# A change to a kernel

A Trainium2 kernel in Tile. Each change is traced through the code before it is run; then its result is given, and at the end why.

## The inputs

From the reference program:

~~~python
D_MODEL = 1024
BATCH = 1
SEQ = 2048
DEPTH = 1
ATTN_HEADS = 8
ATTN_KV_HEADS = 2
ATTN_HEAD_DIM = 64
WINDOW = 128
DN_HEADS = 4
DN_KEY_DIM = 128
DN_VALUE_DIM = 128
CONV_WIDTH = 4
CHUNK = 64
D_FF = 4 * D_MODEL
LN_EPS = 1e-5
RMS_EPS = 1e-6
DEEPNORM_ALPHA = (2 * DEPTH) ** 0.25
DEEPNORM_BETA = (8 * DEPTH) ** -0.25
ATTN_Q_W = ATTN_HEADS * ATTN_HEAD_DIM
ATTN_KV_W = ATTN_KV_HEADS * ATTN_HEAD_DIM
DN_QK_W = DN_HEADS * DN_KEY_DIM
DN_V_W = DN_HEADS * DN_VALUE_DIM
DN_CONV_W = 2 * DN_QK_W + DN_V_W
GATE_W = 2 * D_MODEL
SPLIT_POINTS = (
    ATTN_Q_W,
    ATTN_Q_W + ATTN_KV_W,
    ATTN_Q_W + 2 * ATTN_KV_W,
    ATTN_Q_W + 2 * ATTN_KV_W + DN_CONV_W,
    ATTN_Q_W + 2 * ATTN_KV_W + DN_CONV_W + DN_V_W,
    ATTN_Q_W + 2 * ATTN_KV_W + DN_CONV_W + DN_V_W + DN_HEADS,
    ATTN_Q_W + 2 * ATTN_KV_W + DN_CONV_W + DN_V_W + 2 * DN_HEADS,
)
IN_WIDTH = ATTN_Q_W + 2 * ATTN_KV_W + DN_CONV_W + DN_V_W + 2 * DN_HEADS + GATE_W
_drawn_inputs = setup_inputs
def setup_inputs(seed: int = 0) -> dict:
    key = jax.random.key(seed)
    ks = jax.random.split(key, 16)
    f32 = jnp.float32
    x = jax.random.normal(ks[0], (BATCH, SEQ, D_MODEL), f32)
    w_in = jax.random.normal(ks[1], (DEPTH, D_MODEL, IN_WIDTH), f32) * D_MODEL ** -0.5
    conv_w = jax.random.normal(ks[2], (DEPTH, CONV_WIDTH, DN_CONV_W), f32) * CONV_WIDTH ** -0.5
    attn_sinks = jax.random.normal(ks[3], (DEPTH, ATTN_HEADS), f32) * 0.5
    dn_a_log = jnp.log(jax.random.uniform(ks[4], (DEPTH, DN_HEADS), f32, 1.0, 16.0))
    dt = jnp.exp(jax.random.uniform(ks[5], (DEPTH, DN_HEADS), f32, float(np.log(1e-3)), float(np.log(1e-1))))
    dn_dt_bias = dt + jnp.log(-jnp.expm1(-dt))
    dn_norm_w = 1.0 + 0.02 * jax.random.normal(ks[6], (DEPTH, DN_VALUE_DIM), f32)
    w_attn_out = jax.random.normal(ks[7], (DEPTH, ATTN_Q_W, D_MODEL), f32) * ATTN_Q_W ** -0.5
    w_dn_out = jax.random.normal(ks[8], (DEPTH, DN_V_W, D_MODEL), f32) * DN_V_W ** -0.5
    w_out = jax.random.normal(ks[9], (DEPTH, D_MODEL, D_MODEL), f32) * (D_MODEL ** -0.5 * DEEPNORM_BETA)
    ln1_g = 1.0 + 0.02 * jax.random.normal(ks[10], (DEPTH, D_MODEL), f32)
    ln1_b = 0.02 * jax.random.normal(ks[11], (DEPTH, D_MODEL), f32)
    w_up = jax.random.normal(ks[12], (DEPTH, D_MODEL, D_FF), f32) * D_MODEL ** -0.5
    w_down = jax.random.normal(ks[13], (DEPTH, D_FF, D_MODEL), f32) * (D_FF ** -0.5 * DEEPNORM_BETA)
    ln2_g = 1.0 + 0.02 * jax.random.normal(ks[14], (DEPTH, D_MODEL), f32)
    ln2_b = 0.02 * jax.random.normal(ks[15], (DEPTH, D_MODEL), f32)
    return {"x": x, "w_in": w_in, "conv_w": conv_w, "attn_sinks": attn_sinks,
            "dn_a_log": dn_a_log, "dn_dt_bias": dn_dt_bias, "dn_norm_w": dn_norm_w,
            "w_attn_out": w_attn_out, "w_dn_out": w_dn_out, "w_out": w_out,
            "ln1_g": ln1_g, "ln1_b": ln1_b, "w_up": w_up, "w_down": w_down,
            "ln2_g": ln2_g, "ln2_b": ln2_b}
def setup_inputs(seed=0):
    import zlib
    import numpy as np
    out = dict(_drawn_inputs(seed))
    spreads = {}
    factors = {'attn_sinks': 200.0,
     'dn_a_log': 3.529,
     'dn_norm_w': 26.677,
     'ln1_g': 2.793,
     'ln1_b': 2.695,
     'ln2_g': 23.622,
     'ln2_b': 23.582,
     'w_attn_out': 5.894}
    for name, (base, spread) in spreads.items():
        noise = np.random.default_rng([zlib.crc32(name.encode()), seed]).standard_normal(out[name].shape)
        drawn = base * np.exp(spread * noise) if base else spread * noise
        out[name] = __import__('jax').numpy.asarray(drawn.astype(out[name].dtype))
    for name, factor in factors.items():
        out[name] = (out[name] * factor).astype(out[name].dtype)
    return out
~~~

## The kernel

This version passes the check below. Parts that the changes do not touch are left out, as marked.

~~~python
from contextlib import ExitStack, nullcontext
import concourse.bass as bass
import concourse.tile as tile
from concourse import mybir
from concourse._compat import with_exitstack
from concourse.masks import make_identity
F32 = mybir.dt.float32
F32R = mybir.dt.float32r
AF = mybir.ActivationFunctionType
ALU = mybir.AluOpType
PSUM = bass.MemoryType.PSUM
DRAM = bass.MemoryType.DRAM
P = 128
T = 2048
D = 1024
NK = D // P
TQ = 512
NQ = T // TQ
DFF = 4096
ALPHA = 2.0 ** 0.25
LN_EPS = 1e-5
EPS = 1e-6
NEG = -1e30
COL_AQ, COL_AK, COL_AV = 0, 512, 640
COL_DN, COL_DZ, COL_DB = 768, 2304, 2816
COL_GA, COL_GB = 2824, 3848
def bc(ap, n):
    return ap.unsqueeze(2).to_broadcast([ap.shape[0], ap.shape[1], n])
def bc_mid(ap, n):
    return ap.unsqueeze(1).to_broadcast([ap.shape[0], n, ap.shape[1]])
def flat(ap):
    return ap.rearrange("p a b -> p (a b)")
@with_exitstack
def hybrid_layer(ctx: ExitStack, tc: tile.TileContext, x, w_in, conv_w, sinks, a_log, dt_bias, norm_w,
                 w_attn, w_dn, w_out, ln1_g, ln1_b, w_up, w_down, ln2_g, ln2_b, out):
    nc = tc.nc
    V, A, G, PE = nc.vector, nc.scalar, nc.gpsimd, nc.tensor
    x = x[0]
    out = out[0]
    w_in, w_attn, w_dn, w_out, w_up, w_down = (w[0] for w in (w_in, w_attn, w_dn, w_out, w_up, w_down))
    uid = [0]
    def new(pool, shape, tag, bufs, dt=F32):
        uid[0] += 1
        name = f"{tag}_{uid[0]}"
        n = 1
        for s_ in shape[1:]:
            n *= s_
        if n < 64 and pool in tiny:
            pool = tiny[pool]
        if pool in offchip or n % 32 == 0:
            return pool.tile(shape, dt, tag=tag, name=name, bufs=bufs)
        t = pool.tile([shape[0], -(-n // 32) * 32], dt, tag=tag, name=name, bufs=bufs)[:, 0:n]
        if len(shape) == 2:
            return t
        names = "abc"[0:len(shape) - 1]
        return t.rearrange(f"p ({' '.join(names)}) -> p {' '.join(names)}", **dict(zip(names, shape[1:])))
    offchip = []
    tiny = {}
    dram = ctx.enter_context(tc.tile_pool(name="dram", bufs=1, space=DRAM))
    offchip.append(dram)
    ya_d = [new(dram, [P, 4, TQ], f"ya{q}", 1) for q in range(NQ)]
    yb_d = [new(dram, [P, 4, TQ], f"yb{q}", 1) for q in range(NQ)]
    tg_d = [new(dram, [P, 2 * NK, TQ], f"tg{q}", 1) for q in range(NQ)]
    x1_d = [new(dram, [P, D], f"x1{t}", 1) for t in range(T // P)]
    def pool(stack, name, **kw):
        p_ = stack.enter_context(tc.tile_pool(name=name, bufs=1, reuse_waits="tile", **kw))
        if kw:
            offchip.append(p_)
        return p_
    wpool = pool(ctx, "wpool")
    xpool = pool(ctx, "xpool")
    const = pool(ctx, "const")
    pj = pool(ctx, "pj", space=PSUM)
    WB = 2
    NG = 5
    H_EVAC, H_CONV, H_GRAM, H_BI = 6, 36, 12, 300
    H_INV, H_R, H_VN, H_ST = 11, 8, 8, 8
    H_S, H_T, H_O, H_A0, H_X = 24, 20, 10, 100, 3
    HP = 600
    BI = V
    ST = nc.gpsimd
    BO = nc.sync
    LO = V
    ident = new(const, [P, P], "ident", 1)
    make_identity(nc, ident)
    ctx.enter_context(tc.manual_schedule(engines={mybir.EngineType.PE}))
    def split(raw, hi, lo, lo_eng=None):
        A.activation(hi, raw, AF.Copy)
        (lo_eng or V).tensor_tensor(lo, raw, hi, ALU.subtract)
    wpools = [wpool]
    turn = [0]
    def raw_tile(shape):
        return new(wpools[turn[0] % len(wpools)], [P] + shape, "w", 3 * WB)
    def weights(src, shape, lo_eng=None, load=None):
        raw = raw_tile(shape)
        wp = wpools[turn[0] % len(wpools)]
        turn[0] += 1
        hi = new(wp, [P] + shape, "w", 3 * WB, F32R)
        lo = new(wp, [P] + shape, "w", 3 * WB, F32R)
        with tc.high_priority(offset=HP):
            if load is None:
                nc.sync.dma_start(raw, src)
            else:
                load(raw)
            split(raw, hi, lo, lo_eng)
        return hi, lo
    def acc_bank(shape=(P, TQ)):
        return new(pj, list(shape), "pj", 2)
    def rows(t0):
        return x[t0:t0 + P, :]
    def product(pp, wh, wl, xh, xl, nk, k0=0):
        n = 0
        for k in range(nk):
            for a, b in ((wh, xh), (wh, xl), (wl, xh)):
                PE.matmul(pp, lhsT=a[:, k0 + k, :], rhs=b[k // 4][:, k % 4, :], start=n == 0, stop=n == 3 * nk - 1)
                n += 1
    with ExitStack() as st:
        sb = pool(st, "a_sb")
        late = pool(st, "a_late")
        tiny[sb] = tiny[late] = pool(st, "a_tiny")
        offchip.append(tiny[sb])
        ps = pool(st, "a_ps", space=PSUM)
# ... lines 123 to 126 left out
        def start(gen, wait=0):
            streams.append([gen, wait])
        def tick():
            for s_ in list(streams):
# ... lines 131 to 141 left out
        def drive(*fills):
            for fill in fills:
                for n in fill:
                    for _ in range(n):
                        tick()
        def drain():
            n = 0
            while streams:
                tick()
                n += 1
                assert n < 100000
        def transpose_x(q, kh, dst):
            xh_ = new(xpool, [P, 4, TQ], "xh", 2, F32R)
            xl_ = new(xpool, [P, 4, TQ], "xl", 2, F32R)
            dst[0].append(xh_)
            dst[1].append(xl_)
            for tp in range(2):
                t = raw_tile([2, 4, P])
                turn[0] += 1
                r0 = q * TQ + tp * 256
                with tc.high_priority(offset=HP):
                    nc.sync.dma_start(t.rearrange("p b k c -> p b (k c)"), x[r0:r0 + 256, kh * 512:kh * 512 + 512].rearrange("(b p) c -> p b c", p=P))
                for b in range(2):
                    tb = 2 * tp + b
                    sl = slice(tb * P, (tb + 1) * P)
                    ps_ = new(ps, [P, 4, P], "d", 4)
                    for k in range(4):
                        PE.transpose(ps_[:, k, :], t[:, b, k, :], ident)
                    A.activation(xh_[:, :, sl], ps_, AF.Copy)
                    V.tensor_tensor(xl_[:, :, sl], ps_, xh_[:, :, sl], ALU.subtract)
                    yield H_X
        def only(*gens):
            for gen in gens:
                for n in gen:
                    yield n
# ... lines 177 to 179 left out
        def load_db():
            nc.sync.dma_start(wdb_raw, w_in[:, COL_DB:COL_DB + 8].rearrange("(k p) c -> p k c", p=P))
            split(wdb_raw, wdb[:, :, 0:8], wdb[:, :, 8:16])
        def decay_half(dbp, xt_, kh):
            for k in range(4 * kh, 4 * kh + 4):
                for n in range(2):
# ... lines 186 to 238 left out
        junk = new(sb, [P, P], "junk", 1)
        for q in range(NQ):
            xh, xl = xn
            done = {}
            def count(key):
                done[key] = done.get(key, 0) + 1
            def reached(key, n):
                return lambda: done.get(key, 0) >= n
            def proj(col, evac, lo_eng=G):
                if q == 0:
                    wh, wl = weights(w_in[:, col:col + P].rearrange("(k p) c -> p k c", p=P), [NK, P], lo_eng)
# ... lines 250 to 267 left out
            def small(tag, bufs=1):
                return new(sb, [P, 4, 4], tag, bufs)
            def bank(shape=(P, 4, P)):
                return new(ps, list(shape), "d", 4)
            def t2(dt=F32):
                return new(sb, [P, 4, P], "t2", 6, dt)
            beta, g, gl, neg = small("beta"), small("g"), small("gl"), small("neg")
# ... lines 275 to 277 left out
            def decay_proj():
                yield from decay_half(dbp0, (xh, xl), 1)
                start(decay(dbp0), 6)
                yield 1
# ... lines 282 to 327 left out
            vsc, bb, eqc = small("vsc"), small("bb"), small("eqc")
            def conv(gi, dst, pp):
                cin = new(sb, [P, 3 + TQ], "cin", 2)
                A.activation(cin[:, 3:], pp, AF.Copy)
# ... lines 332 to 340 left out
                V.scalar_tensor_tensor(dst, r(th), 1.0, r(acc), ALU.add, ALU.mult)
            def token_major(src):
                tp = bank()
                for c in range(4):
# ... lines 345 to 358 left out
                def evac(pp):
                    conv((4, 0)[which] + h, dst, pp)
                    start(later(), H_CONV)
# ... lines 362 to 369 left out
                def evac(pp):
                    vf = new(sb, [P, 4, P], "vf", 1)
                    conv(8 + h, vf, pp)
                    start(later(vf), H_CONV)
# ... lines 374 to 376 left out
            def gram():
# ... lines 378 to 382 left out
                V.tensor_scalar(eqc, ssq, EPS * P, 4 * EPS * EPS * P, ALU.mult, ALU.add)
                def halves(c, hp):
                    src = kq[:, 2 * hp:2 * hp + 2, c, :]
                    hi, lo = (t2(F32R).rearrange("p (h w) t -> p h (w t)", h=2) for _ in range(2))
# ... lines 387 to 569 left out
                def evac(pp):
                    tg = new(late, [P, TQ], "tg", 2)
                    A.activation(tg, pp, AF.Tanh, scale=0.5)
                    ST.dma_start(tg_d[q][:, m, :], tg)
# ... lines 574 to 673 left out
            def matrices():
                yield reached("decay", 1)
                yield from decay_matrices()
# ... lines 677 to 714 left out
            drain()
    wpool2 = pool(ctx, "wpool2")
    xpool2 = pool(ctx, "xpool2")
    wpools[:] = [wpool, wpool2]
    def transpose_x1(s, dst, bank):
        for half in range(2):
            p_ = (xpool2, xpool)[half]
            xh = [new(p_, [P, 4, TQ], "xh", 2, F32R) for _ in range(2)]
            xl = [new(p_, [P, 4, TQ], "xl", 2, F32R) for _ in range(2)]
            dst.append((xh, xl))
            for tb in range(4):
                t = raw_tile([D])
                turn[0] += 1
                with tc.high_priority(offset=HP):
                    nc.sync.dma_start(t, x1_d[s * 8 + half * 4 + tb])
                sl = slice(tb * P, (tb + 1) * P)
                for kh in range(2):
                    ps_ = bank((P, 4, P))
                    for k in range(4):
                        PE.transpose(ps_[:, k, :], t[:, (kh * 4 + k) * P:(kh * 4 + k + 1) * P], ident)
                    A.activation(xh[kh][:, :, sl], ps_, AF.Copy)
                    V.tensor_tensor(xl[kh][:, :, sl], ps_, xh[kh][:, :, sl], ALU.subtract)
                    yield
    def layer_norm(pool, r, gt, bt_, mh, dst, stats=None, halves=False, lend=False):
        if stats is None:
            stats = new(pool, [P, 2, 6], "bn", 2)
            for i in range(2):
                V.bn_stats(stats[:, i, :], r[:, i * 512:(i + 1) * 512])
        mv = new(pool, [P, 2], "mv", 2)
        V.bn_aggr(mv, stats.rearrange("p a b -> p (a b)"))
        rs = new(pool, [P, 1], "rs", 2)
        V.tensor_scalar(rs, mv[:, 1:2], LN_EPS, None, ALU.add)
        G.tensor_tensor(rs, rs, mh, ALU.pow)
        if lend:
            V.scalar_tensor_tensor(r, r, mv[:, 0:1], gt, ALU.subtract, ALU.mult)
            A.activation(r, r, AF.Copy, scale=rs)
            G.tensor_tensor(r, r, bt_, ALU.add)
            return ST.dma_start(dst, r)
        parts = [slice(0, 512), slice(512, 1024)] if halves else [slice(0, D)]
        for c in parts:
            V.scalar_tensor_tensor(r[:, c], r[:, c], mv[:, 0:1], gt[:, c], ALU.subtract, ALU.mult)
        for c in parts:
            V.scalar_tensor_tensor(r[:, c], r[:, c], rs, bt_[:, c], ALU.mult, ALU.add)
            (nc.sync if halves else ST).dma_start(dst[:, c], r[:, c])
    with ExitStack() as st:
        sb = pool(st, "b_sb")
        tiny[sb] = pool(st, "b_tiny")
        offchip.append(tiny[sb])
        ps = pool(st, "b_ps", space=PSUM)
        def prepare(q):
            xp = (xpool2, xpool)[q % 2]
            ys = []
            for src in (ya_d[q], yb_d[q]):
                yh = new(xp, [P, 4, TQ], "xh", 2, F32R)
                yl = new(xp, [P, 4, TQ], "xl", 2, F32R)
                for hf in range(2):
                    yr = new(sb, [P, 2, TQ], "yr", 4)
                    if q == 0:
                        with tc.high_priority(offset=HP):
                            loads.append(nc.sync.dma_start(yr, src[:, 2 * hf:2 * hf + 2, :]))
                    else:
                        G.dma_start(yr, src[:, 2 * hf:2 * hf + 2, :])
                    split(yr, yh[:, 2 * hf:2 * hf + 2, :], yl[:, 2 * hf:2 * hf + 2, :])
                ys.append((yh, yl))
            return ys
        norms = []
        loads = []
        ready = prepare(0)
        gt = new(sb, [P, D], "lng", 1)
        G.dma_start(gt, ln1_g[0].partition_broadcast(P))
        bt_ = new(sb, [P, D], "lnb", 1)
        G.dma_start(bt_, ln1_b[0].partition_broadcast(P))
        mh = new(sb, [P, 1], "mh", 1)
        V.memset(mh, -0.5)
        for q in range(NQ):
            t0 = q * TQ
            ys = ready
            mgh = new(sb, [P, NK, TQ], "mgh", 1, F32R)
            mgl = new(sb, [P, NK, TQ], "mgl", 1, F32R)
            for m in range(NK):
                gates = []
                for i in range(2):
                    th = new(sb, [P, TQ], "tg", 6)
                    G.dma_start(th, tg_d[q][:, i * NK + m, :])
                    gates.append(th)
                if m > 0 and norms:
                    r, dst = norms.pop(0)
                    layer_norm(sb, r, gt, bt_, mh, dst)
                if m == 3 and q + 1 < NQ:
                    ready = prepare(q + 1)
                ms = slice(m * P, (m + 1) * P)
                def load_y(raw):
                    wa = w_attn.rearrange("(j t d) c -> j d t c", j=2, t=4)
                    for j in range(2):
                        nc.sync.dma_start(raw[64 * j:64 * j + 64, 0:4, :], wa[j][:, :, ms])
                    nc.sync.dma_start(raw[:, 4:8, :], w_dn[:, ms].rearrange("(k p) c -> p k c", p=P))
                with (tc.issue_after(loads[-1].ins) if q == 0 and m >= 2 else nullcontext()):
                    wh, wl = weights(None, [NK, P], load=load_y)
                mixed = []
                for i in range(2):
# ... lines 815 to 819 left out
                A.activation(mgh[:, m, :], gates[0], AF.Copy, scale=0.5)
                V.scalar_tensor_tensor(mgl[:, m, :], gates[0], 0.5, mgh[:, m, :], ALU.mult, ALU.subtract)
            xt = []
            steps = transpose_x1(0, xt, acc_bank) if q == NQ - 1 else iter(())
            rt = []
            for tb in range(4):
                r = new(sb, [P, D], "r", 4)
                G.dma_start(r, rows(t0 + tb * P))
                rt.append(r)
            for ch in range(2):
                cs = slice(ch * 512, ch * 512 + 512)
                accs = [new(ps, [P, 512], "b", 6) for _ in range(4)]
                for kk in range(4):
                    src = w_out[kk * 256:kk * 256 + 256, cs].rearrange("(k p) c -> p k c", p=P)
                    wh, wl = weights(src, [2, 512])
                    for tb in range(4):
                        if tb % 2 == 0:
                            next(steps, None)
                        ts_ = slice(tb * P, tb * P + P)
                        for k in range(2):
                            kg = 2 * kk + k
# ... lines 841 to 844 left out
            for tb in range(4):
                norms.append((rt[tb], x1_d[q * 4 + tb]))
        while norms:
            r, dst = norms.pop(0)
            layer_norm(sb, r, gt, bt_, mh, dst)
    with ExitStack() as st:
        sb = pool(st, "c_sb")
        tiny[sb] = pool(st, "c_tiny")
        offchip.append(tiny[sb])
        ps = pool(st, "c_ps", space=PSUM)
        gt = new(sb, [P, D], "lng", 1)
        G.dma_start(gt, ln2_g[0].partition_broadcast(P))
        bt_ = new(sb, [P, D], "lnb", 1)
        G.dma_start(bt_, ln2_b[0].partition_broadcast(P))
        mh = new(sb, [P, 1], "mh", 1)
        V.memset(mh, -0.5)
        TS = 1024
        HC = 512
        for s in range(T // TS):
            acc = []
            for tb in range(8):
                r = new(sb, [P, D], "r", 8)
                with (tc.issue_after(store.ins) if s else nullcontext()):
                    G.dma_start(r, x1_d[s * 8 + tb])
                acc.append(r)
            last = s == T // TS - 1
            for hc in range(DFF // HC):
                hh, hl, relus = {}, {}, []
                for m in range(HC // P):
                    c0 = hc * HC + m * P
                    back = 4
                    with (tc.issue_after(relus[-back].ins) if len(relus) >= back else nullcontext()):
                        wh, wl = weights(w_up[:, c0:c0 + P].rearrange("(k p) c -> p k c", p=P), [NK, P])
                    for half in range(2):
                        pp = acc_bank()
                        product(pp, wh, wl, *xt[half], NK)
                        rl = new(sb, [P, 512], "rl", 2)
                        h_ = new(sb, [P, 512], "hh", 10, F32R)
                        l_ = new(sb, [P, 512], "hl", 10, F32R)
                        with tc.high_priority(offset=200):
                            relus.append(A.activation(rl, pp, AF.Relu))
                            A.activation(h_, rl, AF.Square)
                            V.tensor_tensor(rl, rl, rl, ALU.mult)
                            V.tensor_tensor(l_, rl, h_, ALU.subtract)
                        hh[m, half], hl[m, half] = h_, l_
                xt_next = []
                steps = transpose_x1(s + 1, xt_next, lambda sh: new(ps, list(sh), "dn", 6)) if hc == DFF // HC - 1 and not last else iter(())
                def down(ch, tb, wd):
                    cs = slice(ch * 512, ch * 512 + 512)
                    half, sl = tb // 4, slice((tb % 4) * P, (tb % 4 + 1) * P)
                    pp = new(ps, [P, 512], "dn", 6)
                    n = 0
                    for k in range(4):
                        wh, wl = wd[k // 2]
                        for a, b in ((hh, wh), (hh, wl), (hl, wh)):
                            PE.matmul(pp, lhsT=a[k, half][:, sl], rhs=b[:, k % 2, :], start=n == 0, stop=n == 11)
                            n += 1
                    V.scalar_tensor_tensor(acc[tb][:, cs], acc[tb][:, cs], ALPHA if hc == 0 else 1.0, pp, ALU.mult, ALU.add)
                def down_weights(ch):
                    cs = slice(ch * 512, ch * 512 + 512)
                    r0 = hc * HC
                    return [weights(w_down[r0 + kk * 256:r0 + kk * 256 + 256, cs].rearrange("(k p) c -> p k c", p=P), [2, 512])
                            for kk in range(2)]
                if hc < DFF // HC - 1:
                    for ch in range(2):
                        wd = down_weights(ch)
                        for tb in range(8):
                            down(ch, tb, wd)
                else:
                    wd = [down_weights(0), down_weights(1)]
                    for tb in range(8):
                        stats = new(sb, [P, 2, 6], "bn", 2)
                        for ch in range(2):
                            next(steps, None)
                            down(ch, tb, wd[ch])
                            V.bn_stats(stats[:, ch, :], acc[tb][:, ch * 512:ch * 512 + 512])
                        t0 = s * TS + tb * P
                        store = layer_norm(sb, acc[tb], gt, bt_, mh, out[t0:t0 + P, :], stats, last and tb == 7, not last)
                    xt = xt_next
_INS = ["x", "w_in", "conv_w", "attn_sinks", "dn_a_log", "dn_dt_bias", "dn_norm_w", "w_attn_out", "w_dn_out", "w_out",
        "ln1_g", "ln1_b", "w_up", "w_down", "ln2_g", "ln2_b"]
_OUTS = [((1, 2048, 1024), "float32")]
def kernel(**inputs):
# ... lines 928 to 934 left out
    for name in _INS:
        a = _np.ascontiguousarray(inputs[name])
        arrays[f"in_{name}_dram"] = a
        args.append(nc.dram_tensor(f"in_{name}_dram", a.shape, _mybir.dt.from_np(a.dtype), kind="ExternalInput").ap())
    for i, (shape, dtype) in enumerate(_OUTS):
        dt = _mybir.dt.from_np(_np.dtype(dtype))
        args.append(nc.dram_tensor(f"out_{i}_dram", shape, dt, kind="ExternalOutput").ap())
# ... lines 942 to 947 left out
~~~

## The check

Each version is built for the chip and then run in the instruction-level simulator with its race detector on. The run must end, and the outputs must be finite and agree with the reference within bounds. A version can fail by a data race, a semaphore race, a deadlock, NaN or inf, wrong values, a read of memory that it has not written, or a refusal by the build. The simulator fills memory that was never written with NaN and refuses most reads of bytes that still belong to an earlier tile. Tile gives a tile its slot at its first write; tiles of one tag take their slots in the order in which the code first writes them, while other ready work may be reordered; a deadlock over slots is found when the kernel is built. The race detector takes semaphore waits and drains, with what follows from them, as order. Queue order serves between TensorE's matmuls and transposes, except in the row-tile case below; on another engine it does not order a compute instruction's write after an earlier compute instruction's read, whatever the distance. It also counts as data races, when nothing orders them, two engines on one PSUM bank and 32-partition quadrant, reads included; two matmuls from different row tiles of one tiling mode into one bank and quadrant; and two Pool instructions in which different Q7 cores both read or both write the same 16 partitions, the cores being counted from each operand's start partition. A wait on an engine's compute instruction covers its earlier compute instructions. Most reads of SBUF or PSUM bytes last written under another tensor's name are refused, padding included.

## Change 1, to the kernel above

~~~diff
--- before.py
+++ after.py
@@ -151,8 +151,8 @@
                 n += 1
                 assert n < 100000
         def transpose_x(q, kh, dst):
-            xh_ = new(xpool, [P, 4, TQ], "xh", 2, F32R)
-            xl_ = new(xpool, [P, 4, TQ], "xl", 2, F32R)
+            xp = new(xpool, [P, 2, 4, TQ], f"x{2 + kh}", 1, F32R)
+            xh_, xl_ = xp[:, 0], xp[:, 1]
             dst[0].append(xh_)
             dst[1].append(xl_)
             for tp in range(2):
@@ -715,93 +715,138 @@
             drain()
     wpool2 = pool(ctx, "wpool2")
     xpool2 = pool(ctx, "xpool2")
+    xpool3 = pool(ctx, "xpool3")
+    rpool = pool(ctx, "rpool")
+    lnpool = pool(ctx, "lnpool")
+    lnt = pool(ctx, "lnt")
+    offchip.append(lnt)
     wpools[:] = [wpool, wpool2]
-    def transpose_x1(s, dst, bank):
-        for half in range(2):
-            p_ = (xpool2, xpool)[half]
-            xh = [new(p_, [P, 4, TQ], "xh", 2, F32R) for _ in range(2)]
-            xl = [new(p_, [P, 4, TQ], "xl", 2, F32R) for _ in range(2)]
-            dst.append((xh, xl))
-            for tb in range(4):
-                t = raw_tile([D])
-                turn[0] += 1
-                with tc.high_priority(offset=HP):
-                    nc.sync.dma_start(t, x1_d[s * 8 + half * 4 + tb])
-                sl = slice(tb * P, (tb + 1) * P)
-                for kh in range(2):
-                    ps_ = bank((P, 4, P))
-                    for k in range(4):
-                        PE.transpose(ps_[:, k, :], t[:, (kh * 4 + k) * P:(kh * 4 + k + 1) * P], ident)
-                    A.activation(xh[kh][:, :, sl], ps_, AF.Copy)
-                    V.tensor_tensor(xl[kh][:, :, sl], ps_, xh[kh][:, :, sl], ALU.subtract)
-                    yield
-    def layer_norm(pool, r, gt, bt_, mh, dst, stats=None, halves=False, lend=False):
+    x1t_d = [new(dram, [P, 2, 2, 4, TQ], f"x1t{s}", 1) for s in range(2)]
+    xsum_d = [new(dram, [P, 4, 4 * TQ], f"xsum{s}", 1) for s in range(2)]
+    def slot(dt=F32R):
+        t = new(wpools[turn[0] % 2], [P, 2, TQ], "w", 3 * WB, dt)
+        turn[0] += 1
+        return t
+    def xslot(i, shape=(2, 4, TQ), dt=F32R):
+        p_ = (xpool2, xpool2, xpool, xpool, xpool3, xpool3, xpool3)[i]
+        return new(p_, [P] + list(shape), f"x{i}", 1, dt)
+    def row_tile():
+        return new(rpool, [P, D], "r", 4)
+    def layer_norm(r, gt, bt_, mh, dst, stats=None, halves=False):
         if stats is None:
-            stats = new(pool, [P, 2, 6], "bn", 2)
+            stats = new(lnt, [P, 2, 6], "bn", 2)
             for i in range(2):
                 V.bn_stats(stats[:, i, :], r[:, i * 512:(i + 1) * 512])
-        mv = new(pool, [P, 2], "mv", 2)
+        mv = new(lnt, [P, 2], "mv", 2)
         V.bn_aggr(mv, stats.rearrange("p a b -> p (a b)"))
-        rs = new(pool, [P, 1], "rs", 2)
+        rs = new(lnt, [P, 1], "rs", 2)
         V.tensor_scalar(rs, mv[:, 1:2], LN_EPS, None, ALU.add)
         G.tensor_tensor(rs, rs, mh, ALU.pow)
-        if lend:
-            V.scalar_tensor_tensor(r, r, mv[:, 0:1], gt, ALU.subtract, ALU.mult)
-            A.activation(r, r, AF.Copy, scale=rs)
-            G.tensor_tensor(r, r, bt_, ALU.add)
-            return ST.dma_start(dst, r)
         parts = [slice(0, 512), slice(512, 1024)] if halves else [slice(0, D)]
         for c in parts:
             V.scalar_tensor_tensor(r[:, c], r[:, c], mv[:, 0:1], gt[:, c], ALU.subtract, ALU.mult)
         for c in parts:
             V.scalar_tensor_tensor(r[:, c], r[:, c], rs, bt_[:, c], ALU.mult, ALU.add)
             (nc.sync if halves else ST).dma_start(dst[:, c], r[:, c])
+    def block_sums(t, b11, b12, b21, b22, eng):
+        eng.tensor_tensor(t[:, 0], b12, b11, ALU.subtract)
+        eng.tensor_tensor(t[:, 1], b22, b12, ALU.subtract)
+        eng.tensor_tensor(t[:, 3], b22, t[:, 0], ALU.subtract)
+        eng.tensor_tensor(t[:, 2], b21, t[:, 3], ALU.subtract)
+    def x_sums(s, tile_, n):
+        for c in range(4 * TQ // n):
+            cs = slice(c * n, c * n + n)
+            t = tile_(c)
+            nc.sync.dma_start(t, x1t_d[s].rearrange("p a b k t -> p (a b) (k t)")[:, :, cs])
+            yield
+            block_sums(t, t[:, 0], t[:, 1], t[:, 2], t[:, 3], G)
+            ST.dma_start(xsum_d[s][:, :, cs], t)
+            yield
+    SEVEN = (("A11", "B11", "X"), ("S1", "T1", "Z"), ("S2", "T2", "X"), ("A12", "B21", "Y"),
+             ("S3", "T3", "X"), ("S4", "B22", "Z"), ("A22", "T4", "X"))
+    LEFT = [a for a, _, _ in SEVEN]
+    RIGHT = [b for _, b, _ in SEVEN]
+    HOME = {"B11": 0, "T1": 1, "T2": 2, "T3": 3, "B21": 4, "B22": 5, "T4": 6}
+    SUMS = {"T1": 0, "T3": 1, "T4": 2, "T2": 3}
+    def x_operand(s, name, dst, raws, lo_eng=None):
+        t = xslot(HOME[name])
+        if name in SUMS:
+            src = xsum_d[s][:, SUMS[name], :]
+        else:
+            src = x1t_d[s][:, int(name[1]) - 1, int(name[2]) - 1].rearrange("p k t -> p (k t)")
+        hi, lo = (t[:, i].rearrange("p k t -> p (k t)") for i in range(2))
+        for i, raw in enumerate(raws):
+            cs = slice(i * D, i * D + D)
+            nc.sync.dma_start(raw, src[:, cs])
+            split(raw, hi[:, cs], lo[:, cs], lo_eng)
+        dst[name] = (hi, lo)
+    xops = [{}, {}]
+    norms = []
+    gt = new(lnpool, [P, D], "lng", 1)
+    bt_ = new(lnpool, [P, D], "lnb", 1)
+    mh = new(lnt, [P, 1], "mh", 1)
     with ExitStack() as st:
         sb = pool(st, "b_sb")
-        tiny[sb] = pool(st, "b_tiny")
-        offchip.append(tiny[sb])
         ps = pool(st, "b_ps", space=PSUM)
         def prepare(q):
-            xp = (xpool2, xpool)[q % 2]
             ys = []
-            for src in (ya_d[q], yb_d[q]):
-                yh = new(xp, [P, 4, TQ], "xh", 2, F32R)
-                yl = new(xp, [P, 4, TQ], "xl", 2, F32R)
+            for i, src in enumerate((ya_d[q], yb_d[q])):
+                t = xslot(2 * (q % 2) + i)
+                yh, yl = t[:, 0], t[:, 1]
                 for hf in range(2):
-                    yr = new(sb, [P, 2, TQ], "yr", 4)
+                    hs = slice(2 * hf, 2 * hf + 2)
+                    raw = stage[:, 2 * i + hf]
                     if q == 0:
                         with tc.high_priority(offset=HP):
-                            loads.append(nc.sync.dma_start(yr, src[:, 2 * hf:2 * hf + 2, :]))
+                            loads.append(nc.sync.dma_start(raw, src[:, hs, :]))
                     else:
-                        G.dma_start(yr, src[:, 2 * hf:2 * hf + 2, :])
-                    split(yr, yh[:, 2 * hf:2 * hf + 2, :], yl[:, 2 * hf:2 * hf + 2, :])
+                        G.dma_start(raw, src[:, hs, :])
+                    split(raw, yh[:, hs, :], yl[:, hs, :])
                 ys.append((yh, yl))
             return ys
-        norms = []
+        stage = xslot(5, (4, 2, TQ), F32)
+        turned = []
         loads = []
         ready = prepare(0)
-        gt = new(sb, [P, D], "lng", 1)
         G.dma_start(gt, ln1_g[0].partition_broadcast(P))
-        bt_ = new(sb, [P, D], "lnb", 1)
         G.dma_start(bt_, ln1_b[0].partition_broadcast(P))
-        mh = new(sb, [P, 1], "mh", 1)
         V.memset(mh, -0.5)
+        tgs = xslot(4, (8, TQ), F32)
+        tgn = 0
+        def turn_rows(r, t):
+            s, th, tb = t // 8, t // 4 % 2, t % 4
+            for kh in range(2):
+                ps_ = acc_bank((P, 4, P))
+                for k in range(4):
+                    PE.transpose(ps_[:, k, :], r[:, (kh * 4 + k) * P:(kh * 4 + k + 1) * P], ident)
+                xt = new(sb, [P, 4, P], "xt", 2)
+                A.activation(xt, ps_, AF.Copy)
+                G.dma_start(x1t_d[s][:, kh, th, :, tb * P:tb * P + P], xt)
         for q in range(NQ):
             t0 = q * TQ
             ys = ready
-            mgh = new(sb, [P, NK, TQ], "mgh", 1, F32R)
+            lastq = q == NQ - 1
+            mgh = xslot(6, (NK, TQ))
             mgl = new(sb, [P, NK, TQ], "mgl", 1, F32R)
+            if q == NQ - 1:
+                sums = x_sums(0, lambda c: stage[:, 2 * (c % 2):2 * (c % 2) + 2].rearrange("p a b t -> p (a b) t"), TQ)
             for m in range(NK):
                 gates = []
                 for i in range(2):
-                    th = new(sb, [P, TQ], "tg", 6)
+                    th = tgs[:, tgn % 8, :]
+                    tgn += 1
                     G.dma_start(th, tg_d[q][:, i * NK + m, :])
                     gates.append(th)
                 if m > 0 and norms:
-                    r, dst = norms.pop(0)
-                    layer_norm(sb, r, gt, bt_, mh, dst)
-                if m == 3 and q + 1 < NQ:
+                    r, t = norms.pop(0)
+                    layer_norm(r, gt, bt_, mh, x1_d[t])
+                    turned.append((r, t, m + 2))
+                if turned and turned[0][2] <= m:
+                    turn_rows(*turned.pop(0)[:2])
+                if m == 3 and not lastq:
                     ready = prepare(q + 1)
+                if lastq:
+                    next(sums, None)
                 ms = slice(m * P, (m + 1) * P)
                 def load_y(raw):
                     wa = w_attn.rearrange("(j t d) c -> j d t c", j=2, t=4)
@@ -810,7 +855,6 @@
                     nc.sync.dma_start(raw[:, 4:8, :], w_dn[:, ms].rearrange("(k p) c -> p k c", p=P))
                 with (tc.issue_after(loads[-1].ins) if q == 0 and m >= 2 else nullcontext()):
                     wh, wl = weights(None, [NK, P], load=load_y)
-                mixed = []
                 for i in range(2):
                     yh, yl = ys[i]
                     pp = new(ps, [P, TQ], "b", 6)
@@ -819,11 +863,16 @@
                 V.tensor_tensor(gates[0], gates[0], gates[1], ALU.add)
                 A.activation(mgh[:, m, :], gates[0], AF.Copy, scale=0.5)
                 V.scalar_tensor_tensor(mgl[:, m, :], gates[0], 0.5, mgh[:, m, :], ALU.mult, ALU.subtract)
-            xt = []
-            steps = transpose_x1(0, xt, acc_bank) if q == NQ - 1 else iter(())
+            while turned:
+                turn_rows(*turned.pop(0)[:2])
+            early = iter(("B11", "T1", "T2", "T3", "B21")) if lastq else iter(())
+            ne = 0
+            if lastq:
+                for _ in sums:
+                    pass
             rt = []
             for tb in range(4):
-                r = new(sb, [P, D], "r", 4)
+                r = row_tile()
                 G.dma_start(r, rows(t0 + tb * P))
                 rt.append(r)
             for ch in range(2):
@@ -832,9 +881,11 @@
                 for kk in range(4):
                     src = w_out[kk * 256:kk * 256 + 256, cs].rearrange("(k p) c -> p k c", p=P)
                     wh, wl = weights(src, [2, 512])
+                    name = next(early, None)
+                    if name:
+                        x_operand(0, name, xops[0], [flat(stage[:, 2 * (ne % 2) + i]) for i in range(2)])
+                        ne += 1
                     for tb in range(4):
-                        if tb % 2 == 0:
-                            next(steps, None)
                         ts_ = slice(tb * P, tb * P + P)
                         for k in range(2):
                             kg = 2 * kk + k
@@ -843,84 +894,274 @@
                 for tb in range(4):
                     V.scalar_tensor_tensor(rt[tb][:, cs], rt[tb][:, cs], ALPHA, accs[tb], ALU.mult, ALU.add)
             for tb in range(4):
-                norms.append((rt[tb], x1_d[q * 4 + tb]))
-        while norms:
-            r, dst = norms.pop(0)
-            layer_norm(sb, r, gt, bt_, mh, dst)
+                norms.append((rt[tb], q * 4 + tb))
+    NG = DFF // TQ
+    NP = DFF // 256
+    h_d = [[new(dram, [P, 2, 7, 2, 256], f"h{g}_{s}", 1) for s in range(2)] for g in range(NG)]
+    wsum_d = [new(dram, [P, 4, 2, TQ], f"ws{g}", 1) for g in range(NG)]
+    fps = pool(ctx, "f_ps", space=PSUM)
+    wd = [[[w_down[g * TQ:(g + 1) * TQ, :].rearrange("(k i p) (j c) -> i j p k c", k=2, i=2, j=2)[i, j] for j in range(2)] for i in range(2)]
+          for g in range(NG)]
+    def up_weights(p, dst):
+        r = [slot(F32) for _ in range(2)]
+        for i in range(2):
+            c0 = p * 256 + i * P
+            nc.sync.dma_start(r[i].rearrange("p a (k c) -> p (a k) c", c=P), w_up[:, c0:c0 + P].rearrange("(k p) c -> p k c", p=P))
+        yield
+        a11, a12, a21, a22 = r[0][:, 0, :], r[0][:, 1, :], r[1][:, 0, :], r[1][:, 1, :]
+        s = slot(F32)
+        s3, s1 = s[:, 0, :], s[:, 1, :]
+        def part(name, src):
+            t = slot()
+            dst[name] = (t[:, 0, :], t[:, 1, :])
+            split(src, t[:, 0, :], t[:, 1, :])
+        part("A11", a11)
+        V.tensor_tensor(s1, a21, a22, ALU.add)
+        yield
+        part("S1", s1)
+        V.tensor_tensor(s3, a11, a21, ALU.subtract)
+        yield
+        V.tensor_tensor(a11, s1, a11, ALU.subtract)
+        part("S2", a11)
+        yield
+        part("A12", a12)
+        yield
+        V.tensor_tensor(a12, a12, a11, ALU.subtract)
+        part("S3", s3)
+        yield
+        part("S4", a12)
+        yield
+        part("A22", a22)
+        yield
+    def down_sums():
+        for g in range(NG):
+            for k in range(2):
+                for ch in range(2):
+                    t = row_tile().rearrange("p (n c) -> p n c", n=4)
+                    cs = slice(ch * 256, ch * 256 + 256)
+                    for i in range(2):
+                        for j in range(2):
+                            nc.sync.dma_start(t[:, 2 * i + j, :], wd[g][i][j][:, k, cs])
+                    yield
+                    block_sums(t, t[:, 0], t[:, 1], t[:, 2], t[:, 3], G)
+                    ST.dma_start(wsum_d[g][:, :, k, cs], t)
+                    yield
+    def late_rows(r0):
+        xin = row_tile()
+        nc.sync.dma_start(xin, x1_d[r0])
+        yield
+        xout = row_tile().rearrange("p (h k c) -> p h k c", h=2, k=4)
+        for kh in range(2):
+            ps_ = acc_bank((P, 4, P))
+            for k in range(4):
+                PE.transpose(ps_[:, k, :], xin[:, (kh * 4 + k) * P:(kh * 4 + k + 1) * P], ident)
+            A.activation(xout[:, kh], ps_, AF.Copy)
+            ST.dma_start(x1t_d[1][:, kh, 1, :, r0 % 4 * P:r0 % 4 * P + P], xout[:, kh])
+            yield
+    def hidden(g, tq, dst):
+        s, u = tq // 2, tq % 2
+        for i, name in enumerate(LEFT):
+            if i % 2 == 0:
+                raw = slot(F32)
+                n = min(2, len(LEFT) - i)
+                nc.sync.dma_start(raw[:, 0:n], h_d[g][s][:, u, i:i + n].rearrange("p n k c -> p n (k c)"))
+            t = slot()
+            dst[name] = (t[:, 0, :], t[:, 1, :])
+            split(raw[:, i % 2], t[:, 0, :], t[:, 1, :])
+            yield
+    dx = []
+    dn = [0]
+    def down_operand(g, i, dst, raw):
+        name = RIGHT[i]
+        o = dn[0] % 8
+        dn[0] += 1
+        while len(dx) <= o // 2:
+            dx.append(xslot(len(dx), (2, 2, 2, TQ)))
+        t = dx[o // 2][:, o % 2]
+        if name in SUMS:
+            load = lambda raw: nc.sync.dma_start(raw, wsum_d[g][:, SUMS[name]])
+        else:
+            load = lambda raw: nc.sync.dma_start(raw, wd[g][int(name[1]) - 1][int(name[2]) - 1])
+        load(raw)
+        for k in range(2):
+            split(raw[:, k], t[:, 0, k], t[:, 1, k], G)
+        dst[name] = (t[:, 0], t[:, 1])
+    def side_work():
+        rest = list(norms)
+        for r, t in rest:
+            layer_norm(r, gt, bt_, mh, x1_d[t])
+            for _ in range(4):
+                yield
+        for r, t in rest:
+            yield from late_rows(t)
+        yield
+        yield from x_sums(1, lambda c: row_tile().rearrange("p (n c) -> p n c", n=4), 256)
+        yield from down_sums()
+    bops, hops = {}, {}
     with ExitStack() as st:
-        sb = pool(st, "c_sb")
-        tiny[sb] = pool(st, "c_tiny")
-        offchip.append(tiny[sb])
-        ps = pool(st, "c_ps", space=PSUM)
-        gt = new(sb, [P, D], "lng", 1)
-        G.dma_start(gt, ln2_g[0].partition_broadcast(P))
-        bt_ = new(sb, [P, D], "lnb", 1)
-        G.dma_start(bt_, ln2_b[0].partition_broadcast(P))
-        mh = new(sb, [P, 1], "mh", 1)
-        V.memset(mh, -0.5)
-        TS = 1024
-        HC = 512
-        for s in range(T // TS):
-            acc = []
-            for tb in range(8):
-                r = new(sb, [P, D], "r", 8)
-                with (tc.issue_after(store.ins) if s else nullcontext()):
-                    G.dma_start(r, x1_d[s * 8 + tb])
-                acc.append(r)
-            last = s == T // TS - 1
-            for hc in range(DFF // HC):
-                hh, hl, relus = {}, {}, []
-                for m in range(HC // P):
-                    c0 = hc * HC + m * P
-                    back = 4
-                    with (tc.issue_after(relus[-back].ins) if len(relus) >= back else nullcontext()):
-                        wh, wl = weights(w_up[:, c0:c0 + P].rearrange("(k p) c -> p k c", p=P), [NK, P])
-                    for half in range(2):
-                        pp = acc_bank()
-                        product(pp, wh, wl, *xt[half], NK)
-                        rl = new(sb, [P, 512], "rl", 2)
-                        h_ = new(sb, [P, 512], "hh", 10, F32R)
-                        l_ = new(sb, [P, 512], "hl", 10, F32R)
-                        with tc.high_priority(offset=200):
-                            relus.append(A.activation(rl, pp, AF.Relu))
-                            A.activation(h_, rl, AF.Square)
-                            V.tensor_tensor(rl, rl, rl, ALU.mult)
-                            V.tensor_tensor(l_, rl, h_, ALU.subtract)
-                        hh[m, half], hl[m, half] = h_, l_
-                xt_next = []
-                steps = transpose_x1(s + 1, xt_next, lambda sh: new(ps, list(sh), "dn", 6)) if hc == DFF // HC - 1 and not last else iter(())
-                def down(ch, tb, wd):
-                    cs = slice(ch * 512, ch * 512 + 512)
-                    half, sl = tb // 4, slice((tb % 4) * P, (tb % 4 + 1) * P)
-                    pp = new(ps, [P, 512], "dn", 6)
-                    n = 0
+        sb = pool(st, "u_sb")
+        wops = {}
+        for _ in up_weights(0, wops):
+            pass
+        for name in ("B22", "T4"):
+            x_operand(0, name, xops[0], [flat(slot(F32)) for _ in range(2)])
+        side = side_work()
+        for s in range(2):
+            xo = xops[s]
+            for p in range(NP):
+                wo = wops
+                wops = {}
+                turn_over = s == 0 and p == NP - 1
+                final = s == 1 and p == NP - 1
+                wsteps = hidden(0, 0, hops) if final else up_weights((p + 1) % NP, wops)
+                banks = {b: new(fps, [P, TQ], b, 2) for b in "XYZ"}
+                kept, h = {}, {}
+                g, k2 = p // 2, p % 2
+                def tile_c():
+                    return new(sb, [P, TQ], "c", 11)
+                def keep(name, bank):
+                    kept[name] = tile_c()
+                    A.activation(kept[name], bank, AF.Copy)
+                def out_block(name, bank, other):
+                    c = h[name] = tile_c()
+                    if other is None:
+                        A.activation(c, bank, AF.Relu)
+                    else:
+                        V.tensor_tensor(c, bank, kept[other], ALU.add)
+                        A.activation(c, c, AF.Relu)
+                    A.activation(c, c, AF.Square)
+                def store(name, t):
+                    ST.dma_start(h_d[g][s][:, :, LEFT.index(name), k2, :], t.rearrange("p (u c) -> p u c", u=2))
+                for n, (a, b, bank) in enumerate(SEVEN):
+                    dst = banks[bank]
+                    ah, al = wo[a]
+                    bh, bl = xo[b]
+                    first = n in (0, 1, 3)
                     for k in range(4):
-                        wh, wl = wd[k // 2]
-                        for a, b in ((hh, wh), (hh, wl), (hl, wh)):
-                            PE.matmul(pp, lhsT=a[k, half][:, sl], rhs=b[:, k % 2, :], start=n == 0, stop=n == 11)
-                            n += 1
-                    V.scalar_tensor_tensor(acc[tb][:, cs], acc[tb][:, cs], ALPHA if hc == 0 else 1.0, pp, ALU.mult, ALU.add)
-                def down_weights(ch):
-                    cs = slice(ch * 512, ch * 512 + 512)
-                    r0 = hc * HC
-                    return [weights(w_down[r0 + kk * 256:r0 + kk * 256 + 256, cs].rearrange("(k p) c -> p k c", p=P), [2, 512])
-                            for kk in range(2)]
-                if hc < DFF // HC - 1:
-                    for ch in range(2):
-                        wd = down_weights(ch)
-                        for tb in range(8):
-                            down(ch, tb, wd)
-                else:
-                    wd = [down_weights(0), down_weights(1)]
-                    for tb in range(8):
-                        stats = new(sb, [P, 2, 6], "bn", 2)
-                        for ch in range(2):
-                            next(steps, None)
-                            down(ch, tb, wd[ch])
-                            V.bn_stats(stats[:, ch, :], acc[tb][:, ch * 512:ch * 512 + 512])
-                        t0 = s * TS + tb * P
-                        store = layer_norm(sb, acc[tb], gt, bt_, mh, out[t0:t0 + P, :], stats, last and tb == 7, not last)
-                    xt = xt_next
+                        ks = slice(k * P, k * P + P)
+                        xs = slice(k * TQ, k * TQ + TQ)
+                        for m, (l, r) in enumerate(((ah, bh), (ah, bl), (al, bh))):
+                            PE.matmul(dst, lhsT=l[:, ks], rhs=r[:, xs], start=first and k == 0 and m == 0,
+                                      stop=k == 3 and m == 2, skip_group_check=not first)
+                    if n == 0:
+                        keep("P1", dst)
+                    elif n == 1:
+                        keep("P5", dst)
+                    elif n == 2:
+                        keep("U2", dst)
+                    elif n == 3:
+                        out_block("A11", dst, "P1")
+                        store("A11", h["A11"])
+                    elif n == 4:
+                        out_block("A22", dst, "P5")
+                        store("A22", h["A22"])
+                    elif n == 5:
+                        out_block("A21", dst, "U2")
+                        s1, s2 = tile_c(), tile_c()
+                        V.tensor_tensor(s1, h["A21"], h["A22"], ALU.add)
+                        store("S1", s1)
+                        V.tensor_tensor(h["A21"], h["A11"], h["A21"], ALU.subtract)
+                        store("S3", h["A21"])
+                        V.tensor_tensor(s2, s1, h["A11"], ALU.subtract)
+                        store("S2", s2)
+                    else:
+                        out_block("A12", dst, None)
+                        store("A12", h["A12"])
+                        s4 = tile_c()
+                        V.tensor_tensor(s4, h["A12"], s2, ALU.subtract)
+                        store("S4", s4)
+                    next(wsteps, None)
+                    if n in (0, 2, 3, 5):
+                        next(side, None)
+                    if turn_over:
+                        x_operand(1, b, xops[1], [row_tile() for _ in range(2)], G if n % 2 else V)
+                    if final:
+                        for i in {0: (0, 1), 1: (2, 3), 2: (4, 5), 4: (6,)}.get(n, ()):
+                            down_operand(0, i, bops, row_tile().rearrange("p (k c) -> p k c", k=2))
+                for _ in wsteps:
+                    pass
+        for _ in side:
+            pass
+    with ExitStack() as st:
+        sb = pool(st, "d_sb")
+        acc = {}
+        def tiles_of(tq):
+            return [8 * (tq // 2) + 4 * half + 2 * (tq % 2) + j for half in range(2) for j in range(2)]
+        def load_acc(tq):
+            big = xslot(3 + tq, (4, D), F32) if tq else None
+            for i, t in enumerate(tiles_of(tq)):
+                acc[t] = big[:, i, :] if tq else row_tile()
+                nc.sync.dma_start(acc[t], x1_d[t])
+        touched = set()
+        def add(t, ch, bank):
+            cs = slice(ch * TQ, ch * TQ + TQ)
+            V.scalar_tensor_tensor(acc[t][:, cs], acc[t][:, cs], 1.0 if (t, ch) in touched else ALPHA, bank, ALU.mult, ALU.add)
+            touched.add((t, ch))
+        gt = new(lnpool, [P, D], "lng", 1)
+        nc.sync.dma_start(gt, ln2_g[0].partition_broadcast(P))
+        bt_ = new(lnpool, [P, D], "lnb", 1)
+        nc.sync.dma_start(bt_, ln2_b[0].partition_broadcast(P))
+        def norm_out(t):
+            r = acc[t]
+            junk = new(sb, [P, D], "junk", 2)
+            st_ = new(lnt, [P, 4], "st", 4)
+            A.activation(junk, r, AF.Copy, accum_out=st_[:, 0:1])
+            V.tensor_scalar(st_[:, 1:2], st_[:, 0:1], -1.0 / D, None, ALU.mult)
+            A.activation(junk, r, AF.Square, bias=st_[:, 1:2], accum_out=st_[:, 2:3])
+            V.tensor_scalar(st_[:, 3:4], st_[:, 2:3], 1.0 / D, LN_EPS, ALU.mult, ALU.add)
+            G.tensor_tensor(st_[:, 3:4], st_[:, 3:4], mh, ALU.pow)
+            V.scalar_tensor_tensor(r, r, st_[:, 1:2], gt, ALU.add, ALU.mult)
+            A.activation(r, r, AF.Copy, scale=st_[:, 3:4])
+            G.tensor_tensor(r, r, bt_, ALU.add)
+            nc.sync.dma_start(out[t * P:t * P + P, :], r)
+        load_acc(0)
+        for g in range(NG):
+            bo = bops
+            bops = {}
+            last = g == NG - 1
+            for tq in range(4):
+                ho = hops
+                hops = {}
+                if g == 0 and tq < 3:
+                    load_acc(tq + 1)
+                hsteps = hidden(g + (tq + 1) // 4, (tq + 1) % 4, hops) if not (last and tq == 3) else iter(())
+                xb = [new(*((pj, [P, TQ], "pj", 2) if tq % 2 else (fps, [P, TQ], "X", 2))) for _ in range(2)]
+                zb = [new(fps, [P, TQ], "Z", 2) for _ in range(2)]
+                yb = [new(fps, [P, TQ], "Y", 2) for _ in range(2)]
+                banks = {"X": xb, "Y": yb, "Z": zb}
+                stats = [new(lnt, [P, 2, 6], f"bl{j}", 1) for j in range(2)] if last and tq == 3 else None
+                for n, (a, b, bank) in enumerate(SEVEN):
+                    ah, al = ho[a]
+                    bh, bl = bo[b]
+                    first = n in (0, 1, 3)
+                    for j in range(2):
+                        dst = banks[bank][j]
+                        for k in range(2):
+                            ks = slice(k * 256 + j * P, k * 256 + j * P + P)
+                            for m, (l, r) in enumerate(((ah, bh), (ah, bl), (al, bh))):
+                                PE.matmul(dst, lhsT=l[:, ks], rhs=r[:, k], start=first and k == 0 and m == 0,
+                                          stop=k == 1 and m == 2, skip_group_check=not first)
+                        t1, t2 = tiles_of(tq)[j], tiles_of(tq)[2 + j]
+                        t, ch = ((t1, 0), (t2, 1), (t1, 1), (t1, 0), (t2, 1), (t1, 1), (t2, 0))[n]
+                        add(t, ch, dst)
+                        if last and n == 5:
+                            norm_out(t1)
+                        if stats and n == 4:
+                            V.bn_stats(stats[j][:, 1, :], acc[t2][:, TQ:])
+                        if last and n == 6:
+                            if stats:
+                                V.bn_stats(stats[j][:, 0, :], acc[t2][:, 0:TQ])
+                                layer_norm(acc[t2], gt, bt_, mh, out[t2 * P:t2 * P + P, :], stats[j], True)
+                            else:
+                                norm_out(t2)
+                    next(hsteps, None)
+                    if not last:
+                        if tq == 1 and n == 3:
+                            down_operand(g + 1, 0, bops, new(sb, [P, 2, TQ], "dr", 3))
+                        if tq == 3 and n < 6:
+                            down_operand(g + 1, n + 1, bops, new(sb, [P, 2, TQ], "dr", 3))
+                for _ in hsteps:
+                    pass
 _INS = ["x", "w_in", "conv_w", "attn_sinks", "dn_a_log", "dn_dt_bias", "dn_norm_w", "w_attn_out", "w_dn_out", "w_out",
         "ln1_g", "ln1_b", "w_up", "w_down", "ln2_g", "ln2_b"]
 _OUTS = [((1, 2048, 1024), "float32")]
~~~

### Trace

1. Hunks in order.
- `transpose_x`: `xh`, `xl` become halves of one `xpool` tile, tag `x2` or `x3`, 1 slot.
- New pools `xpool3`, `rpool`, `lnpool`, `lnt`; DRAM `x1t_d`, `xsum_d`; helpers `slot` (tag `w`), `xslot` (`x0` to `x6`), `row_tile` (`r`, 4), `block_sums`, `x_sums`, `x_operand`; `lend` removed.
- Phase b: `stage` in `x5`, gate ring `tgs` in `x4`, `mgh` in `x6`, `turn_rows` on `pj`.
- `mixed` removed; `early` operands; `norms` holds tile numbers.
- FFN rewritten as seven block products: `h_d`, `wsum_d`, PSUM tags X, Y, Z, tag `c` (11), ring `dx`, `norm_out`.

2. `transpose_x`: each `kh` still has 16 KiB, fully written over tb 0 to 3. The callers of `transpose_x` are left out.

3. Does SBUF fit? `w` 2×6×4096 = 49152; `x0` to `x6` 7×16384 = 114688; `r` 16384; `lnpool` 8192; `ident` 512; sum 188928. `lnt` at 32-byte padding: bn 128, mv 64, rs 64, mh 32, st 128, bl 128 = 544. `u_sb` adds 11×2048 = 22528, giving 212000. `b_sb` (16384+4096) and `d_sb` (8192+12288) add 20480, giving 209952. The Trainium skill, "SBUF — State Buffer", gives about 208 KiB usable; by that rounded figure (about 212992 bytes) 992 spare at the peak. Left-out lines could hold further `const` tiles.

4. PSUM: `pj` 2 banks plus `b_ps` 6; `fps` (3 tags × 2) opens after `b_ps` closes. Eight each time.

5. `block_sums` in place. `t0 = b12-b11` (T1); `t1 = b22-b12` (T3), with `b12` still intact; `t3 = b22-T1` (T2); `t2 = b21-T2` (minus T4). `SUMS` maps T1:0, T3:1, T4:2, T2:3, which matches. All operands are SBUF from partition 0, legal on GpSimd, with the same cores on the same partitions.

6. `up_weights`: `s1 = a21+a22`; `s3 = a11-a21` is traced before `a11` becomes S2; `part("A12")` precedes `a12-a11` = S4. Every source is read before it is overwritten.

7. Up products. X: P1, then +P6 = U2, +P7 = U3, then −P4 = C21. Z: P5, +P3. Y: P2. n=3 gives P2+P1 = C11; n=4 gives U3+P5 = C22; n=5 gives P5+P3+U2 = C12 (hidden block 0, token half 1), named "A21" for the token-major down product; n=6 gives C21, named "A12". The transposed naming is consistent. `start` is set only at n=0, 1, 3, each on its own bank. The Trainium skill, "PSUM — Partial Sum Buffer", says the written bits stay set until the next first matmul, and allows a synchronised read of a partial sum. It also warns against engines sharing a bank; `keep` and the n=2 matmuls touch one tile, which Tile serialises.

8. Indices. Hidden column is p·256+i·128 = g·512+k2·256+i·128, and `wd` splits rows as `(k i p)`: equal. `store` splits 512 tokens as u×256; `ks = k*256+j*P` picks tokens u·256+j·128, and `tiles_of` gives 8s+4·half+2u+j. For tq=3: tiles 10, 11, 14, 15. `hidden` loads i=0,2,4 in pairs and i=6 alone, reading only `raw[:, 0]` there.

9. Down adds. (t1,0): P1, P2. (t2,1): P5, U3. (t1,1): U2, P5+P3. (t2,0): C21. `touched` applies ALPHA once per half. `norm_out(t1)` at n=5 follows both halves; the stats of t2 come at n=4 and n=6, when each half is complete.

10. Is anything read from DRAM before it is written? Tiles 4 to 7 are normalised in q=2 at m=1 to 4 and turned at m=3 to 6, so `x1t_d[0]` is full before `x_sums(0)` in q=3; eight `next` calls cover 4 chunks. Tiles 8 to 11 turn in q=3. `side_work` takes 16 steps for norms, 12 for `late_rows`, 1, 16 for `x_sums(1)` (step 45), and 64 for `down_sums` (step 109). At four steps per p, `turn_over` starts after step 60 and `final` after 124, so `xsum_d[1]` and `wsum_d` are complete. `gt` is rebound only after `side` is drained.

11. `x` slots. q=3 uses `x2`, `x3` and `tgs` until the m loop ends; `early` then takes `x0` to `x4`, staged through `stage`, which `prepare` last used in q=2. B22 takes `x5` after the last `stage` read, T4 takes `x6` after the `w_out` matmuls. `turn_over` replaces operand b after step n's matmuls. In `final`, `dx` takes `x0` at n=0, `x1` at n=1, `x2` at n=2, `x3` at n=4, each after B11, T1, T2, T3. `load_acc` takes `x4` to `x6` after the up loop. No tile waits on a later TensorE step.

12. `dx` ring. g=0 fills o=0 to 6. g=1: operand 0 goes to the empty o=7, operand n+1 to o=n after step n of tq=3. g=2: operand 0 at count 14 goes to o=6, unused by g=1; then o=7, 0, … follow g=1's order. For g=7 the ring has only shifted back further. Nothing live is overwritten.

13. `w` slots, six per pool, alternating. `up_weights` takes 10 per round: r0, s, S1, A12, S4 in one pool; r1, A11, S2, S3, A22 in the other. After n=1 the first holds old A12, S4, r0, s; S1 makes five. The second holds four old plus r1, then swaps one for one. B22 and T4 stage two raws per pool beside at most four: six. `hidden` takes 11, parity flips, and a pool holds four old plus new A11, five, after n=0.

14. `r` slots: the four `rt` are released by turning before the next four; in the up loop they go at p=0 to 3, before `late_rows` needs two. `turn_over` needs two beside one side tile. `c` needs 10 per p of 11. X, Z and Y of the next trip wait only on earlier reads.

15. `norm_out`: column 0 is the row sum, column 1 minus the mean, column 2 the centred squares, column 3 the inverse deviation; each is written before it is read. The Trainium skill, "ScalarE activation tables: per-element evaluation and per-set limits", says the accumulator output works with any table. On `skip_group_check` the Trainium skill does not say. The removed `issue_after` edges carried no data order.

16. Weighing. No printed line gives a certain fault. Possible, in order of meeting: a space refusal, with under 1000 bytes of margin; then extra rounding from the block sums, which are fp32 and split into hi and lo, so a small multiple of the earlier error. The riskiest new access is the overwrite of `dx` while `bo` is live, closed by `if tq == 3 and n < 6:` standing after step n's matmuls. The version should pass.

Verdict before the run: it passes the check (chance of passing: 64 in 100).

### Result

The version passed the check.

## Why change 1 passed

A near version produced NaN or inf:

~~~text
NonfiniteError: xsum1_2160_11556 has 131072 nan elements, 100%
~~~

From that version to this one:

~~~diff
--- before.py
+++ after.py
@@ -991,6 +991,6 @@
         for r, t in rest:
             layer_norm(r, gt, bt_, mh, x1_d[t])
-            yield
-            yield
+            for _ in range(4):
+                yield
         for r, t in rest:
             yield from late_rows(t)
@@ -1072,5 +1072,5 @@
                         store("S4", s4)
                     next(wsteps, None)
-                    if n in (2, 5):
+                    if n in (0, 2, 3, 5):
                         next(side, None)
                     if turn_over:
~~~

The easiest place to break is the hand-paced generator `side_work`. Its last rows feed `xsum_d[1]`, which `x_operand(1, b, xops[1], ...)` loads under `turn_over`, at s=0, p=15. The rule comes from the code: `x_sums` writes only when it is stepped, and a load traced before the store has no earlier write to wait for.

With four yields per norm, the steps are 16 + 12 + 1 + 16 = 45, since `x_sums(1, ..., 256)` has 8 chunks of two yields and step 45 traces the last store. The line `if n in (0, 2, 3, 5):` gives 4 steps per p, so 60 are done before p=15.

The near version had two yields per norm and `if n in (2, 5):`. Norms take 8 steps, `late_rows` ends at 20, the bare yield is 21, and the stores come at steps 23, 25, …, 37. Only 30 steps precede p=15, so chunks 0 to 3 are stored. The load of T1 at n=1 with `i = 1` reads columns 1024 to 2047, not yet written: 128×1024 = 131072 elements, all NaN, under the name `xsum1`, as the message says. The loads of T2, T3 and T4 are traced after step 31 stores chunk 4, so only the load of T1 is wholly NaN. On a chip that load would likely take stale DRAM (not run).

The trace in hindsight. The forecast was right. Step 10 decided it: 45 side steps against 60 before `turn_over`, and 109 against 124 before `final`; both recount. Step 3's sums recount to 212000 and "992 spare", but they assume 32-byte padding in `lnt`, which is in `offchip` and so is padded by the pool, not by `new`, and no further `const` tiles; the exact margin is not settled by the printed code, and the build accepted it. Step 13's "four old plus new A11, five" was stated without the per-pool count, but it holds: one pool keeps S1, S2, S4 and A22, and after the parity flip the new A11 joins them. Step 2 rested on left-out lines (callers of `transpose_x`), and step 15 on unstated `skip_group_check` behaviour. The pass settles space, slot deadlock and rounding for this check.

To carry over. Where a generator's stores are paced by `next` calls inside another loop, count the steps up to its last store and compare with the steps taken before the first load of that DRAM buffer is traced.
